# A change to a kernel

A Trainium2 kernel in Tile. Each change is traced through the code before it is run; then its result is given, and at the end why.

## The inputs

From the reference program:

~~~python
D_MODEL = 1024
BATCH = 1
SEQ = 512
DEPTH = 2
CHUNK = 64
PE_DIM = 256
EPS = 1e-6
M_HEADS = 4
M_DK = 256
M_DV = 256
M_QK = M_HEADS * M_DK
M_V = M_HEADS * M_DV
CONV_K = 4
R_HEADS = 4
R_DK = 256
R_DV = 512
R_QK = R_HEADS * R_DK
R_V = R_HEADS * R_DV
ROPE_BASE = 10000.0
D_FF = 4 * D_MODEL
IN_SIZES = (M_QK, M_QK, M_V, M_V, M_HEADS, M_HEADS, R_QK, R_QK, R_V, R_V, D_MODEL, D_MODEL)
N_IN = M_QK * 2 + M_V * 2 + M_HEADS * 2 + R_QK * 2 + R_V * 2 + D_MODEL * 2
F_GATE_OFFSET = M_QK * 2 + M_V * 2 + M_HEADS
kernel_name = "hybrid_mlstm_retention_griffin_block"
_drawn_inputs = setup_inputs
def setup_inputs(seed: int = 0) -> dict:
    key = jax.random.key(seed)
    ks = jax.random.split(key, 24)
    f32 = jnp.float32
    def nrm(k, shape, scale):
        return jax.random.normal(k, shape, f32) * scale
    def gain(k, shape):
        return 1.0 + 0.05 * jax.random.normal(k, shape, f32)
    b_in = nrm(ks[4], (DEPTH, N_IN), 0.02)
    f_bias = jnp.linspace(3.0, 6.0, M_HEADS, dtype=f32)[None, :] + nrm(ks[5], (DEPTH, M_HEADS), 0.1)
    b_in = b_in.at[:, F_GATE_OFFSET:F_GATE_OFFSET + M_HEADS].set(f_bias)
    return {
        "x": nrm(ks[0], (BATCH, SEQ, D_MODEL), 1.0),
        "p": nrm(ks[1], (DEPTH, BATCH, SEQ, PE_DIM), 1.0),
        "norm1_g": gain(ks[2], (DEPTH, D_MODEL)),
        "w_in": nrm(ks[3], (DEPTH, D_MODEL, N_IN), D_MODEL ** -0.5),
        "b_in": b_in,
        "conv_w": nrm(ks[6], (DEPTH, CONV_K, 2 * M_QK), CONV_K ** -0.5),
        "conv_b": nrm(ks[7], (DEPTH, 2 * M_QK), 0.02),
        "m_norm_g": gain(ks[8], (DEPTH, M_V)),
        "r_norm_g": gain(ks[9], (DEPTH, R_V)),
        "w_bm": nrm(ks[10], (DEPTH, M_V, D_MODEL), M_V ** -0.5),
        "w_br": nrm(ks[11], (DEPTH, R_V, D_MODEL), R_V ** -0.5),
        "w_out": nrm(ks[12], (DEPTH, D_MODEL, D_MODEL), D_MODEL ** -0.5),
        "norm2_g": gain(ks[13], (DEPTH, D_MODEL)),
        "w_ff1": nrm(ks[14], (DEPTH, D_MODEL, D_FF), D_MODEL ** -0.5),
        "b_ff1": nrm(ks[15], (DEPTH, D_FF), 0.02),
        "w_ff2": nrm(ks[16], (DEPTH, D_FF, D_MODEL), D_FF ** -0.5),
        "b_ff2": nrm(ks[17], (DEPTH, D_MODEL), 0.02),
        "norm3_g": gain(ks[18], (DEPTH, D_MODEL)),
        "w_pe_gate": nrm(ks[19], (DEPTH, D_MODEL, D_MODEL), D_MODEL ** -0.5),
        "w_pe": nrm(ks[20], (DEPTH, PE_DIM, D_MODEL), PE_DIM ** -0.5),
        "final_g": gain(ks[21], (D_MODEL,)),
    }
def setup_inputs(seed=0):
    import zlib
    import numpy as np
    out = dict(_drawn_inputs(seed))
    spreads = {}
    factors = {'conv_b': 8.0, 'm_norm_g': 3.27, 'r_norm_g': 2.972, 'b_ff2': 3.229, 'norm3_g': 7.145}
    for name, (base, spread) in spreads.items():
        noise = np.random.default_rng([zlib.crc32(name.encode()), seed]).standard_normal(out[name].shape)
        drawn = base * np.exp(spread * noise) if base else spread * noise
        out[name] = __import__('jax').numpy.asarray(drawn.astype(out[name].dtype))
    for name, factor in factors.items():
        out[name] = (out[name] * factor).astype(out[name].dtype)
    return out
~~~

## The kernel

This version passes the check below. Parts that the changes do not touch are left out, as marked.

~~~python
from contextlib import ExitStack
import numpy as np
import concourse.bass as bass
import concourse.tile as tile
from concourse import mybir
F32 = mybir.dt.float32
F32R = mybir.dt.float32r
AF = mybir.ActivationFunctionType
OP = mybir.AluOpType
SYNC = mybir.DependencyInfo(mybir.DependencyClass.Sync, mybir.DependencyReason.DATA)
ORDER = mybir.DependencyInfo(mybir.DependencyClass.NoSync, mybir.DependencyReason.DATA)
P = 128
T = 512
NT = T // P
D = 1024
KT = D // P
L = 2
H = 4
EPS = 1e-6
Q = 512
S = 256
UN = 1024
LOOK = 2
GC = 36
WARM = 20
NTMP = 6
RAWS = 4
PIECES = 3
PAD = 32
STEP = 16
ROOM = 64
LAST = 4
SIGN = (1.0, -1.0)
PLACE = (0, STEP)
SEVEN = [[(0, 1), (0, 2), (1, 0), (1, 1), (1, 2)], [(b, p) for b in (2, 3) for p in range(3)]]
CQ, CK, CV, CO, CI, CF = 0, 1024, 2048, 3072, 4096, 4100
CRQ, CRK, CRV, CRG, CGM, CGR = 4104, 5128, 6152, 8200, 10248, 11272
_B = {}
# ... lines 39 to 44 left out
NB = _nb
def ff_order():
    seq = [("f", 0, p) for p in range(4)]
    for b in range(3):
        seq.append(("f", b + 1, 0))
        seq += [("o", b, p) for p in range(4)]
        seq += [("f", b + 1, p) for p in range(1, 4)]
    return seq, [("o", 3, p) for p in range(4)]
PRODUCTS = {"P1": ("A", 0, 0), "P5": ("A", 1, 4), "P2": ("B", 0, 2), "P6": ("B", 1, 5), "P3": ("C", 0, 6),
            "P7": ("C", 1, 3), "P4": ("D", 0, 1)}
PIECE = {"A": ("B11", "t1"), "B": ("B21", "t2"), "C": ("B22", "t3"), "D": ("t4",)}
LOADS = {True: {"A": ("B11", "t1"), "B": ("B21", "t2"), "C": ("B22", "t3"), "D": ("t4",)},
         False: {"A": ("B11", "t1"), "C": ("B22", "t3"), "B": ("B21",)}}
GIVEN = ("B11", "B12", "B21", "B22")
MADE = {"t1": ("B12", "B11"), "t3": ("B12", "B22"), "t2": ("t1", "B22"), "t4": ("t2", "B21")}
ONCHIP = ('gr', 'rqk1')
PLAIN = {"t1": "B12", "t3": "B12"}
READY = {"P5": 2, "P4": 2, "P1": 2, "P2": 4, "P6": 4, "P3": 4, "P7": 4}
AFTER = {"P7": 5}
PACE = {"T8": 60, "pair": 77, "sums": 48, "VS": 96}
VHEADS = (0, 1, 3)
VORDER = (("P5", 0), ("P1", 0), ("P5", 1), ("P1", 1), ("P2", 0), ("P6", 0), ("P6", 1), ("P2", 1), ("P7", 0), ("P3", 0),
          ("P7", 1), ("P3", 1), ("P4", 0), ("P4", 1))
VPIECE = {x + str(e): tuple((y, e) for y in PIECE[x]) for x in "ABC" for e in range(2)}
VPIECE["D"] = (("t4", 0), ("t4", 1))
def share(u):
    return PACE["VS" if u[0] == "VS" else "T8" if u[0] != "PAIR" else "sums" if in_dram(u[1]) else "pair"]
def due(k):
    return 23.75 * min(k + 4, 330) + 26.25 * max(k - 326, 0)
def in_dram(g):
    return g[1][0] == "f"
def on_chip(g):
    return g[1] in ONCHIP
def made_for(g):
    return tuple(x for x in MADE if (in_dram(g) or x in PLAIN) and not (on_chip(g) and x in PLAIN))
def sum_order(index):
    def each(g, *xs):
        return [(g, x, a, p) for x in xs if x in made_for(g) for a in range(len(MADE[x])) for p in range(index[g])]
    def first(g):
        a, b = (each(g, x) for x in ("t1", "t3"))
        n = index[g]
        return a[:n] + b[:n] + a[n:] + b[n:]
    gs = list(index)
    out = first(gs[0])
    for a, b in zip(gs, gs[1:]):
        x, y = each(a, "t2", "t4"), first(b)
        if index[a] > 2:
            out += x + y
            continue
        for k in range(max(len(x), len(y))):
            out += x[k:k + 1] + y[k:k + 1]
    return out + each(gs[-1], "t2", "t4")
def groups():
    g = {}
    for i in range(L):
        def rqk(h):
            return [("w_in", 0, c + k * 256) for k in (h, h + 1) for c in (CRQ, CRK)]
        def rg(h):
            return [("w_in", 0, CRG + h * 512 + 256 * p) for p in range(4)]
        def rv(h):
            if h in VHEADS:
                g[i, f"fv{h}"] = [("V", 512 * e, CRV + h * 512) for e in range(2)]
        rv(0)
        g[i, "rqk0"] = rqk(0)[:2]
        g[i, "rqk1"] = rqk(0)[2:]
        g[i, "gm"] = [("w_in", 0, CGM + 256 * p) for p in (2, 3)]
        rv(1)
        g[i, "rg0"] = rg(0)
        g[i, "rqk2"] = rqk(2)
        rv(2)
        g[i, "rg2"] = rg(2)
        rv(3)
        g[i, "gr"] = [("w_in", 0, CGR + 256 * p) for p in range(4)]
# ... lines 118 to 122 left out
def unit_list(i):
    u = [("IF",)]
    def t8(w, col, row=0):
        u.append(("T8", w, row, col))
    def v(col):
        h = (col - CRV) // 512
        if h in VHEADS:
            u.append(("VS", (i, f"fv{h}"), 0))
            return
        for k in range(4):
            u.append(("V", k, col))
    def pair(g, p):
        u.append(("PAIR", (i, g), p))
    def mqk(h):
        for d in range(2):
            t8("w_in", CQ + h * 256 + d * P)
        for d in range(2):
            t8("w_in", CK + h * 256 + d * P)
    def mo(h):
        for d in range(2):
            t8("w_in", CO + h * 256 + d * P)
    def rqk(h):
        for a in range(2):
            pair(f"rqk{h}" if h < 2 else "rqk2", h % 2 * 2 * (h > 1) + a)
    def rg(h):
        for a in range(2):
            pair(f"rg{h // 2 * 2}", h % 2 * 2 + a)
    def full(w, col=0, row=0, lo=0, hi=8):
        for c in range(lo, hi):
            t8(w, col + c * P, row)
# ... lines 153 to 175 left out
    v(CRV + 512)
    rg(0)
    rqk(2)
    v(CRV + 1024)
    rg(1)
    rqk(3)
    full("w_br")
    v(CRV + 1536)
    rg(2)
    rg(3)
    for p in range(4):
        pair("gr", p)
        full("w_br", 0, 1024, 2 * p, 2 * p + 2)
    full("w_out")
    def pairs(seq):
        for kind, b, p in seq:
            if kind == "f" and (b, p) in SEVEN[b // 2]:
                pair(f"f{b // 2}", SEVEN[b // 2].index((b, p)))
            elif kind == "f":
                t8("w_ff1", b * 1024 + 256 * p)
                t8("w_ff1", b * 1024 + 256 * p + P)
            else:
                pair(f"ff{b}", p)
# ... lines 199 to 204 left out
def build(ctx, tc, ins, out):
    nc = tc.nc
    ve, ac, gp, te = nc.vector, nc.scalar, nc.gpsimd, nc.tensor
    units = [u for i in range(L) for u in unit_list(i)]
    NU = len(units)
    def pool(name, bufs, **kw):
        return ctx.enter_context(tc.tile_pool(name=name, bufs=bufs, **kw))
    def phase(name, side, bufs=1):
        return tc.alloc_tile_pool(name=name, bufs=bufs, side=side, reuse_waits="tile")
# ... lines 214 to 216 left out
    padp.tile([P, PAD], F32, name="pad")
    wpool = pool("w", PIECES)
    pool("step", 1).tile([P, STEP], F32, name="step")
    dpool = pool("d", 1)
    pool("rest", 1).tile([P, ROOM - STEP], F32, name="rest")
# ... lines 222 to 229 left out
    bc = cpool.tile([P, NB], F32, name="bc")
    nc.scalar.dma_start(bc, ins["vecs"][0])
    gain1 = cpool.tile([P, KT], F32, name="gain1")
    ident = cpool.tile([P, P], F32, name="ident")
    ones_r = cpool.tile([P, P], F32R, name="ones_r")
    ones = ones_r.bitcast(F32)
    gp.memset(ones, 1.0)
    nhalf = cpool.tile([P, NT], F32, name="nhalf")
    gp.memset(nhalf, -0.5)
    def ps(name):
        return psum.tile([P, T], F32, name=name, tag="ps")
    def tmp(name, dt=F32):
        return cur["tmp"].tile([P, T], dt, name=name, tag="t", bufs=cur["ntmp"])
    def split(src, hi_ap, lo_ap):
        a = ac.activation(hi_ap, src, AF.Copy)
        return a, ve.tensor_sub(lo_ap, src, hi_ap.bitcast(F32))
    def in_order(kind, *new):
        for a, b in zip(cur.get(kind, ()), new):
            tc.add_manual_dep(b.ins, a.ins.name, ORDER, reason="order of the weights")
        cur[kind] = new
    def turn(*new):
        for b in new:
            if "turn" in cur:
                tc.add_manual_dep(b.ins, cur["turn"].ins.name, ORDER, reason="order of the pairs")
            cur["turn"] = b
    index, given, sums, k = {}, {}, {}, 0
    for g, v in groups().items():
        index[g] = len(v)
        for x in GIVEN:
            given[g, x] = ins["wpairs"][k:k + len(v)]
            k += len(v)
        for x in made_for(g):
            sums[g, x] = tc.dram_tile([len(v), P, Q], F32, name=f"s{len(index)}{x}")
    def block(g, x):
        return given[g, x] if x in GIVEN else sums[g, x]
    def flat(a):
        return a.rearrange("p q -> (p q)").rearrange("(r w) -> r w", r=P // 2)
    steps = sum_order(index)
    made = {g: 0 for g in index}
    def step():
        g, x, a, p = steps[at["step"]]
        at["step"] += 1
        made[g] += 1
        kw = {"accum_op": OP.add} if a else {}
        dma = gp.dma_start(flat(block(g, x)[p]), flat(block(g, MADE[x][a])[p]), max_dma_last_dim=4096, **kw)
        tc.add_manual_dep(dma.ins, cur["mm"].ins.name, SYNC, reason="pace of the sums")
    def pace(part):
        at["pace"] += part
        while at["step"] < len(steps) and due(at["step"]) <= at["pace"]:
            step()
    def next_unit():
        n = at["unit"]
        at["unit"] += 1
        pace(0 if units[n][0] in ("PAIR", "VS") else share(units[n]) // (2 if units[n][0] == "T8" else 1))
        return n
    order = [(n, x) for n, u in enumerate(units) for x in {"PAIR": PIECE, "VS": VPIECE}.get(u[0], (0,))]
    place = {x: k for k, x in enumerate(order)}
    loads = [(n, x) for n, u in enumerate(units) for x in (LOADS[in_dram(u[1])] if u[0] == "PAIR" else VPIECE if u[0] == "VS" else (0,))]
    raws, pieces = {}, {}
    cur["unsummed"] = set()
    def own_sum(key):
        if key in cur["unsummed"]:
            cur["unsummed"].remove(key)
            r = raws[key]
            turn(ve.tensor_tensor(r[:, Q:2 * Q], r[:, 0:Q], r[:, Q:2 * Q], OP.add))
    room = unit_list(0).index(("T8", "w_out", 0, 0))
    cur["room"], cur["more"] = (), None
    at = {"unit": 0, "pace": 0, "prep": 0, "load": 0, "whole": 0, "step": 0}
    def fill_raws(most=RAWS + 1):
        while at["load"] < len(loads) and len(raws) < most:
            n, x = loads[at["load"]]
            r = None
            if n in cur["room"] and cur["more"] not in raws:
                cur["more"] = n, x
                r = cur["low"].tile([P, UN], F32, name=f"wr{at['load']}", tag="wrx", bufs=1)
            elif len(raws) - (cur["more"] in raws) >= RAWS:
                break
            raws[n, x] = r = r or wpool.tile([P, UN], F32, name=f"wr{at['load']}", tag="wr", bufs=RAWS)
            if x:
                _, g, p = units[n]
                assert made[g] == index[g] * sum(len(MADE[x]) for x in made_for(g)), (g, made[g], at["unit"])
                ys = VPIECE[x] if units[n][0] == "VS" else [(y, p) for y in LOADS[in_dram(g)][x]]
                if on_chip(g):
                    ys = [(PLAIN.get(y, y), e) for y, e in ys]
                    if len(ys) > 1 and x != "D":
                        cur["unsummed"].add((n, x)) if x[0] in "AC" else None
                for k, (y, e) in enumerate(ys):
                    in_order("load", nc.sync.dma_start(r[:, k * Q:(k + 1) * Q], block(g, y)[e]))
            elif units[n][0] == "IF":
                in_order("load", nc.sync.dma_start(r[:, :KT * GC], ins["wif"][n * L // NU]))
            else:
# ... lines 321 to 325 left out
    def prep_next():
        n, x = order[at["prep"]]
        at["prep"] += 1
        fill_raws()
        own_sum((n, x))
        small = x == "D" and units[n][0] == "PAIR"
        w = Q if small else UN
        if n >= NU - LAST:
            out_ = [cur["last"].tile([P, w], F32R, name=f"w{a}{n}_{x}", tag="l", bufs=2 * LAST) for a in "hl"]
        else:
            o = 0 if small else 3 * STEP if units[n][0] == "VS" else PLACE[units[n][0] == "PAIR"]
            t = (dpool.tile([P, 2 * w], F32R, name=f"w{n}_{x}", tag="d") if small else
                 wpool.tile([P, 2 * w + ROOM], F32R, name=f"w{n}_{x}", tag="w"))
            out_ = [t[:, o + a * w:o + (a + 1) * w] for a in range(2)]
        f, l = slice(0, Q), slice(Q, 2 * Q)
        if x in ("B", "C", "D") and not in_dram(units[n][1]):
            b = raws[n, "B"]
            if x == "B":
                turn(ve.tensor_tensor(b[:, l], raws.pop((n, "A"))[:, l], raws[n, "C"][:, f], OP.add))
# ... lines 345 to 347 left out
            if x == "D":
                del raws[n, "B"]
        elif x == "A" and not in_dram(units[n][1]):
            r = raws[n, x]
        else:
            r = raws.pop((n, x))
        if units[n][0] == "IF":
            gp.memset(t[:, 0:2 * w].bitcast(F32), 0.0)
            hi, lo = split(r[:, :KT * GC].rearrange("p (k c) -> p k c", c=GC),
# ... lines 357 to 365 left out
        if n != 1:
            in_order("prep", hi, lo)
            turn(lo)
        pieces[n, x] = out_
        if at["prep"] < len(order):
            own_sum(order[at["prep"]])
    def ready(k):
        while at["prep"] < min(len(order), k + 1):
            prep_next()
    def unit(kind):
        n = next_unit()
        assert units[n][0] == kind, (units[n], kind)
        ready(place[n, 0] + LOOK)
        return units[n], *pieces.pop((n, 0))
    def mm3(o, sh, sl, mh, ml, first, last):
        te.matmul(o, sh, mh, start=first, stop=False)
        te.matmul(o, sh, ml, start=False, stop=False)
        cur["mm"] = te.matmul(o, sl, mh, start=False, stop=last)
    def t8(act, name, at_k=None):
        _, wh, wl = unit("T8")
        o = ps(name)
        for k in range(KT):
            if k == KT // 2:
                pace(PACE["T8"] // 2)
            if at_k and k in at_k:
                at_k[k]()
# ... lines 392 to 396 left out
    def acts(pl, name):
        hi, lo = [], []
        for k in range(KT):
            hi.append(pl.tile([P, T], F32R, name=f"{name}h{k}", tag="ah", bufs=KT))
            lo.append(pl.tile([P, T], F32R, name=f"{name}l{k}", tag="al", bufs=KT))
        return hi, lo
    later, behind = [], []
    def follow():
        fs = behind[:]
        behind.clear()
        for f in fs:
            f()
    def flush(whole=True):
        while later:
            later.pop()()
        while whole and behind:
            follow()
    def run_pair(name, act, done):
        n = next_unit()
        assert units[n][0] == "PAIR", units[n]
        bank = {}
        def product(x):
            w, half, j = PRODUCTS[x]
            pace(share(units[n]) / 7)
            ready(place[n, "A"] + READY[x])
            wh, wl = [a[:, half * Q:(half + 1) * Q] for a in pieces[n, w]]
            b = {"P2": "b", "P5": "c", "P3": "c"}.get(x, "a")
            first = x in ("P1", "P2", "P5")
            if first:
                bank[b] = ps(f"{name}{b}")
            o = bank[b][:, 0:S]
            for k in range(4):
                s = slice(k * P, (k + 1) * P)
                h, l = act[k](j)
                f, e = first and k == 0, k == 3
                te.matmul(o, wh[:, s], h, start=f, stop=False, skip_group_check=True)
                te.matmul(o, wh[:, s], l, start=False, stop=False, skip_group_check=True)
                cur["mm"] = te.matmul(o, wl[:, s], h, start=False, stop=e, skip_group_check=True)
            done(x, o)
            if x in AFTER:
                ready(place[n, "A"] + AFTER[x])
        def last():
            product("P4")
            for w in PIECE:
                del pieces[n, w]
        product("P5")
        product("P1")
        flush(False)
        for x in ("P2", "P6", "P3", "P7"):
            product(x)
            if x in ("P2", "P6"):
                follow()
        later.append(last)
    def pair_tiles(name, act, consume, y=None):
        y = y or [tmp(f"{name}y{d}") for d in range(2)]
        a, b = slice(0, S), slice(S, T)
        def done(x, o):
            if x == "P1":
                ac.activation(y[0][:, b], o, AF.Copy)
            elif x == "P5":
                ac.activation(y[1][:, a], o, AF.Copy)
            elif x == "P2":
                turn(ve.tensor_tensor(y[0][:, b], o, y[0][:, b], OP.add))
            elif x == "P6":
                ac.activation(y[1][:, b], o, AF.Copy)
            elif x == "P3":
                turn(ve.tensor_tensor(y[1][:, b], o, y[1][:, b], OP.add))
            elif x == "P7":
                turn(ve.tensor_tensor(y[1][:, a], o, y[1][:, a], OP.add))
            else:
                ac.activation(y[0][:, a], o, AF.Copy)
                behind.append(lambda: consume(y))
        run_pair(name, act, done)
    def pair_operand(name, st, hi, lo):
        v = st.rearrange("p (q t) -> p q t", t=S)
        ve.tensor_tensor(v[:, 4:8:3, :], v[:, 1:3, :], v[:, 0:1, :].to_broadcast([P, 2, S]), OP.subtract)
        ve.scalar_tensor_tensor(v[:, 5, :], v[:, 7, :], -1.0, v[:, 1, :], OP.mult, OP.subtract)
        ve.scalar_tensor_tensor(v[:, 6, :], v[:, 5, :], -1.0, v[:, 3, :], OP.mult, OP.subtract)
        split(v[:, 7, :], hi[1], lo[1])
        split(st[:, 4 * S:7 * S], hi[0][:, 3 * S:6 * S], lo[0][:, 3 * S:6 * S])
    def pair_quarters(st, hi, lo):
        split(st[:, S:4 * S], hi[0][:, 0:3 * S], lo[0][:, 0:3 * S])
    def operand_sums(name, t, hi, lo, u=None):
        u = u or [tmp(f"{name}u{a}") for a in range(2)]
        a, b = slice(0, S), slice(S, T)
        ve.tensor_tensor(u[0][:, a], t[0][:, b], t[0][:, a], OP.subtract)
        ve.tensor_tensor(u[0][:, b], t[1][:, a], t[0][:, a], OP.subtract)
        ve.scalar_tensor_tensor(u[1][:, a], u[0][:, b], -1.0, t[0][:, b], OP.mult, OP.subtract)
        ve.scalar_tensor_tensor(u[1][:, b], u[1][:, a], -1.0, t[1][:, b], OP.mult, OP.subtract)
        split(u[0][:, b], hi[1], lo[1])
        split(u[0][:, a], hi[0][:, a], lo[0][:, a])
        split(u[1], hi[0][:, S:3 * S], lo[0][:, S:3 * S])
    def paired(pl, name, side, long, n, bufs):
        kinds = [(w, a) for w in ("ms" if side == "left" else "sm") for a in "hl"]
        t = {a: [[], []] for a in "hl"}
        for x in range(n):
            for w, a in kinds:
                if x == 0 and (w, a) == kinds[2]:
                    pl.tile([P, STEP if side == "left" else ROOM - STEP], F32, name=f"{name}gap", tag="gap", bufs=1)
                k = "ms".index(w)
                t[a][k].append(pl.tile([P, S if k else long], F32R, name=f"{name}{w}{a}{x}", tag=w + a, bufs=bufs))
        return [[t[a][0][x], t[a][1][x]] for x in range(n) for a in "hl"]
    def sevenfold(act, sums):
        def parts(k):
            def get(j):
                if j < 3:
                    a, c = ((2 * k, 1), (2 * k + 1, 0), (2 * k + 1, 1))[j]
                    return [t[a][:, c * S:(c + 1) * S] for t in act]
                if j == 4:
                    return [t[1] for t in sums[2 * k:2 * k + 2]]
                c = (0, 0, 1, 2)[j - 3]
                return [t[0][:, c * S:(c + 1) * S] for t in sums[2 * k:2 * k + 2]]
            return get
        return [parts(k) for k in range(4)]
    class Norm:
        def __init__(self, name, i, gain, act=None, j0=0, j1=NT):
            self.name, self.i, self.gain = name, i, gain
            self.n = j1 - j0
            self.s = slice(j0 * P, j1 * P)
            self.half = "2" if j0 else ""
            self.act = act
            self.sum = self.d = None
        def col(self, k):
            o, _ = _B[self.gain]
            return gain1[:, k:k + 1] if self.gain == "g1" and self.i else bc[:, o + k:o + k + 1]
        def tile(self, k, x):
            self.operand(k, x)
            self.square(k, x)
        def operand(self, k, x):
            hi, lo = self.act[0][k], self.act[1][k]
            ac.activation(hi, x, AF.Copy, scale=self.col(k))
            ve.scalar_tensor_tensor(lo, x, self.col(k), hi.bitcast(F32), OP.mult, OP.subtract)
        def square(self, k, x, behind=None, adds=None):
            w = self.n * P
            x = x[:, self.s]
            if self.sum is None:
                pl = cur["last"] if self.half else opool
                sq = pl.tile([P, w if self.half else T], F32, name=f"{self.name}sum", tag="ssum", bufs=1)[:, :w]
# ... lines 535 to 537 left out
            if behind is not None and k:
                tc.add_manual_dep(a.ins, behind.ins.name, ORDER, reason="weights ahead of the norm")
            if self.sum is None:
                self.sum = sq
            elif k == KT - 1 and self.n < NT:
                self.tail = sq
            elif adds is not None:
                adds.append(lambda: ve.tensor_tensor(self.sum, self.sum, sq, OP.add))
            elif k == KT - 1 or behind is not None:
                ve.tensor_tensor(self.sum, self.sum, sq, OP.add)
            else:
                gp.tensor_tensor(self.sum, self.sum, sq, OP.add)
        def finish(self):
            n = self.name
            o = ps(f"{n}ss")
            for t in (self.sum,) if self.n == NT else (self.sum, self.tail):
                for j in range(self.n):
                    te.matmul(o[:, 2 * j:2 * j + 2], t[:, j * P:(j + 1) * P], ones[:, 0:2], start=t is self.sum and j == 0,
                              stop=t is not self.sum or self.n == NT, skip_group_check=True)
            ms = cols.tile([P, NT], F32, name=f"{n}ms", tag="ms")[:, 0:self.n]
            ve.tensor_scalar(ms, o[:, 0:2 * self.n].rearrange("p (j e) -> p j e", e=2)[:, :, 0], 1.0 / D, EPS,
                             OP.mult, OP.add)
            self.c = cols.tile([P, NT], F32, name=f"{n}rc", tag="rc")
            gp.tensor_tensor(self.c[:, 0:self.n], ms, nhalf[:, 0:self.n], OP.pow)
        def diagonals(self):
            n, m = self.name, self.n
            w = m * P
            ch = cols.tile([P, NT], F32R, name=f"{n}ch", tag="den")[:, 0:m]
            cl = cols.tile([P, NT], F32, name=f"{n}cl", tag="hv")[:, 0:m]
# ... lines 567 to 578 left out
        def whole(self):
            if self.d is None:
                self.diagonals()
            n, w = self.name, self.n * P
            self.b = ps(f"{n}rp")[:, :w]
            te.matmul(self.b, ones_r, self.d[0], start=True, stop=False)
            te.matmul(self.b, ones_r, self.d[1], start=False, stop=True)
        def spread(self):
            self.whole()
            o = self.b
            self.b = opool.tile([P, T], F32, name=f"{self.name}rb", tag="rb", bufs=1)
            ac.activation(self.b, o, AF.Copy)
    def bcol(i, n, k):
        o, _ = _B[n]
        return bc[:, o + k:o + k + 1]
# ... lines 594 to 611 left out
    def v_tiles(nm):
        t = [cur["low"].tile([P, NT, 576], F32R, name=f"{nm}v{a}", tag=f"v{a}", bufs=1) for a in "hl"]
        return [[v[:, j, :] for j in range(NT)] for v in t]
    def values7(nm, act, bvt, mid=None):
        n = next_unit()
        assert units[n][0] == "VS", units[n]
        vt = [cur["low"].tile([P, NT, 576], F32R, name=f"{nm}v{a}", tag=f"v{a}", bufs=1) for a in "hl"]
        bank, stage = {}, {}
        def quarter(t, a, d):
            return t[:, 2 * a:2 * a + 2, d * S:(d + 1) * S]
        def done(x, o):
            a, d, op, first = {"P1": (1, 0, OP.add, 1), "P2": (1, 0, OP.add, 0), "P4": (0, 0, OP.add, 1),
                               "P5": (0, 1, OP.subtract, 1), "P7": (0, 1, OP.subtract, 0),
                               "P6": (1, 1, OP.subtract, 1), "P3": (1, 1, OP.subtract, 0)}[x]
            if first:
                stage[a, d] = tmp(f"{nm}q{a}{d}").rearrange("p (t c) -> p t c", c=S)
            v = stage[a, d]
            o = o.rearrange("p (t c) -> p t c", c=S)
            b = bvt[:, d * S:(d + 1) * S].rearrange("p (t c) -> p t c", t=1).to_broadcast([P, 2, S])
            turn(ve.tensor_tensor(v, b if first else v, o, op))
            if x in ("P2", "P7", "P3", "P4"):
                split(v, quarter(vt[0], a, d), quarter(vt[1], a, d))
# ... lines 634 to 686 left out
    def scores(nm, qh, ql, kh, kl, decay):
        flush()
        ph = cur["br"].tile([P, 1280], F32R, name=f"{nm}ph", tag="ph")
        pl = cur["br"].tile([P, 1280], F32R, name=f"{nm}pl", tag="pl")
# ... lines 691 to 705 left out
    def attend(nm, pt, vh, vl, c0, n, num):
        ph, pl, offs = pt
        for j in range(NT):
            o = ps(f"{nm}a{j}")
            for i in range(j + 1):
                s = slice(offs[i] + (j - i) * P, offs[i] + (j - i + 1) * P)
                mm3(o[:, :n], ph[:, s], pl[:, s], vh[i][:, c0:c0 + n], vl[i][:, c0:c0 + n], i == 0, i == j)
            ac.activation(num[:, j, :], o[:, :n], AF.Copy)
            if j == 0:
                flush()
    def head_stats(nm, num, dv):
        st = cols.tile([P, NT, 6], F32, name=f"{nm}st", tag="st")
        mv = cols.tile([P, NT, 2], F32, name=f"{nm}mv", tag="mv")
        for j in range(NT):
            ve.bn_stats(st[:, j, :], num[:, j, 0:dv])
            ve.bn_aggr(mv[:, j, :], st[:, j, :])
        return mv
    def head_scale(nm, num, dv, mv, sc):
        for j in range(NT):
            ve.tensor_scalar(num[:, j, 0:dv], num[:, j, 0:dv], mv[:, j, 0:1], sc[:, j:j + 1], OP.subtract, OP.mult)
    def back(nm, num, v):
        o = ps(f"{nm}t{v}")
        for j in range(NT):
            te.transpose(o[:, j * P:(j + 1) * P], num[:, j, v * P:(v + 1) * P], ident)
        return o
    def gated(nm, o, nrm, func, bias):
        g = tmp(f"{nm}g")
        if nrm:
            ve.tensor_tensor(g[:, :T], o, nrm.b, OP.mult)
            o = g[:, :T]
        ac.activation(g[:, :T], o, func, bias=bias)
        return g
    def gate_out(nm, gs, num, gcols, y, k0):
        for v, g in enumerate(gs):
            o = back(nm, num, v)
            ve.scalar_tensor_tensor(g[:, :T], o, gcols[v], g[:, :T], OP.mult, OP.mult)
            split(g[:, :T], y[0][k0 + v], y[1][k0 + v])
    def gate_rows(i, o, nrm):
        n = f"l{i}g"
        b = bcol(i, "bif", 0)
        F_, I_ = slice(32, 32 + H), slice(0, H)
# ... lines 747 to 775 left out
        rr = cur["br"].tile([P, T], F32R, name=n + "rr", tag="rr")
# ... lines 777 to 779 left out
        c = cur["br"].tile([P, 1280], F32, name=n + "c", tag="ph")
# ... lines 781 to 794 left out
    def gate_cols(i, c, m):
        n = f"l{i}g"
        I_ = slice(0, H)
# ... lines 798 to 802 left out
        ct = cpool.tile([P, 40], F32, name=n + "ct", tag="ct")
        ve.tensor_copy(ct, tp[:, 0:40])
        em = cpool.tile([P, NT, H], F32, name=n + "em", tag="em")
        ac.activation(em, tp[:, 40:56].rearrange("p (j h) -> p j h", h=H), AF.Exp, scale=-1.0)
        return ct, em
    def big(name, dt):
        return [bpool.tile([P, T], dt, name=f"{name}{k}", tag="big", bufs=KT) for k in range(KT)]
# ... lines 810 to 816 left out
    for _ in range(WARM):
# ... lines 818 to 826 left out
    for i in range(L):
# ... lines 828 to 834 left out
        sel = cur["br"].tile([P, H, P], F32R, name=f"l{i}sel", tag="sel")
# ... lines 836 to 842 left out
        negb = cols.tile([P, 16], F32, name=f"l{i}negb", tag="negb")
        gp.tensor_scalar(negb, bc[:, ob:ob + 16], -1.0, None, OP.mult)
        cbp = cols.tile([P, 16], F32, name=f"l{i}cbp", tag="cbp")
# ... lines 846 to 850 left out
        fix = cols.tile([P, 3, 16], F32, name=f"l{i}fix", tag="fix", bufs=1)
# ... lines 852 to 855 left out
        _, wh, wl = unit("IF")
# ... lines 857 to 881 left out
        def qk_tiles(nm):
            t = [[cur["low"].tile([P, T], F32R, name=f"{nm}{a}{b}{d}", tag=f"qk{b}", bufs=4)
                  for b in "hl"] for a in "qk" for d in range(2)]
            return ([t[0][0], t[1][0]], [t[0][1], t[1][1]], [t[2][0], t[3][0]], [t[2][1], t[3][1]])
        def m_qk(h, act, nrm, between=None):
            nm = f"l{i}m{h}"
            qk = qk_tiles(nm)
            for d in range(4):
                o = t8(act, f"{nm}z{d}")
                conv_evac(o, f"{nm}{d}", 8 * (d // 2) + 2 * h + d % 2, qk[2 * (d // 2)][d % 2],
                          qk[2 * (d // 2) + 1][d % 2], d < 2, nrm)
                if between:
                    between(d)
            return qk
        def m_scores(h, qk):
# ... lines 897 to 899 left out
            rb = cur["br"].tile([P, T], F32, name=f"{nm}rb", tag="dec")
            ac.activation(rb, o, AF.Copy)
            def decay(a):
                w = T - a * P
                d = tmp(f"{nm}D{a}")
                x_ = 4 * gblk[a, a] + h
                ve.tensor_scalar(d[:, 0:P], rb[:, a * P:(a + 1) * P], gct[:, x_:x_ + 1], 0.0, OP.add, OP.min)
                ac.activation(d[:, 0:P], d[:, 0:P], AF.Exp)
                for j in range(a + 1, NT):
                    x_ = 4 * gblk[a, j] + h
                    ac.activation(d[:, (j - a) * P:(j - a + 1) * P], rb[:, j * P:(j + 1) * P], AF.Exp,
                                  bias=gct[:, x_:x_ + 1])
                gp.affine_select(d[:, 0:P], d[:, 0:P], [[1, P]], OP.is_ge, 0.0, base=0, channel_multiplier=-1)
                return d[:, :w]
            return scores(nm, qk[0], qk[1], qk[2], qk[3], decay)
        def m_attend(h, pt, vv):
            nm = f"l{i}m{h}"
            num = cur["low"].tile([P, NT, 512], F32, name=f"{nm}num", tag="num")
            num = num.rearrange("p a b -> p (a b)")[:, 0:NT * 258].rearrange("p (j c) -> p j c", c=258)
            attend(nm, pt, vv[0], vv[1], (h % 2) * 258, 258, num)
            q = cols.tile([P, NT], F32, name=f"{nm}q", tag="den")
# ... lines 921 to 926 left out
            hv = cols.tile([P, NT], F32, name=f"{nm}hv", tag="hv")
# ... lines 928 to 931 left out
        def m_gates(h, act, nrm):
            return [gated(f"l{i}m{h}o{v}", t8(act, f"l{i}m{h}o{v}"), nrm, AF.Sigmoid, bcol(i, "bo", 2 * h + v))
                    for v in range(2)]
        def m_back(h, gs, num):
            gate_out(f"l{i}m{h}o", gs, num, [bcol(i, "gmn", 2 * h + v) for v in range(2)], ym, 2 * h)
        def r_qk(h, between=None):
            nm = f"l{i}r{h}"
            qk = qk_tiles(nm)
            def rope(a, bn):
                b = [bcol(i, bn, 2 * h + d) for d in range(2)]
                def consume(y):
                    for d in range(2):
                        u = tmp(f"{nm}{bn}u{d}")
                        w = tmp(f"{nm}{bn}w{d}")
                        ve.scalar_tensor_tensor(u, y[0], b[0], trig[d], OP.add, OP.mult)
                        ve.scalar_tensor_tensor(w, y[1], b[1], trig[1 - d], OP.subtract, OP.mult)
                        ve.tensor_tensor(u, u, w, (OP.add, OP.subtract)[d])
                        split(u, qk[2 * a][d], qk[2 * a + 1][d])
                return consume
            for a, bn in ((0, "brq"), (1, "brk")):
                pair_tiles(f"{nm}{bn}", xs, rope(a, bn))
                if between:
                    between(a)
            return qk
        def r_scores(h, qk):
            dg = cur["br"].tile([P, T], F32, name=f"l{i}r{h}dg", tag="dec")
            nc.scalar.dma_start(dg, ins["decay"][h])
            return scores(f"l{i}r{h}", qk[0], qk[1], qk[2], qk[3], lambda a: dg[:, 0:T - a * P])
        def r_attend(h, pt, vv):
            nm = f"l{i}r{h}"
            num = cur["low"].tile([P, NT, 512], F32, name=f"{nm}num", tag="num")
            attend(nm, pt, vv[0], vv[1], 0, 512, num)
            mv = head_stats(nm, num, 512)
            hv = cols.tile([P, NT], F32, name=f"{nm}hv", tag="hv")
            gp.tensor_scalar(hv, mv[:, :, 1], EPS, None, OP.add)
            gp.tensor_tensor(hv, hv, nhalf, OP.pow)
            behind.append(lambda: head_scale(nm, num, 512, mv, hv))
            return num
        def r_out(h, num, y):
            nm = f"l{i}r{h}o"
            gs = {}
            def gates(w):
                def consume(g):
                    for d in range(2):
                        ac.activation(g[d], g[d], AF.Silu, bias=bcol(i, "brg", 4 * h + 2 * w + d), scale=SIGN[d])
                        gs[2 * w + d] = g[d]
                return consume
            for w in range(2):
                pair_tiles(f"{nm}{w}", xs, gates(w))
            for v in (0, 1, 3, 2):
                if v == 3:
                    flush()
                o = back(nm, num, v)
                ve.scalar_tensor_tensor(gs[v], o, bcol(i, "grn", 4 * h + v), gs[v], OP.mult, OP.mult)
                split(gs[v], y[0][(4 * h) % 8 + v], y[1][(4 * h) % 8 + v])
        def gm_gates(p):
            def consume(g):
                for d in range(2):
                    ac.activation(g[d], g[d], AF.Sigmoid, bias=bcol(i, "bgm", 2 * p + d), scale=SIGN[d])
                    gm[2 * p + d] = g[d]
            pair_tiles(f"l{i}bgm{p}", xs, consume)
        def gm_tile(c, act, nrm):
            g = gated(f"l{i}bgm{c}", t8(act, f"l{i}bgm{c}"), nrm, AF.Sigmoid, bcol(i, "bgm", c))
            nc.scalar.dma_start(gm_dram[i, c], g)
        low = cur["br"].tile([P, KT, T], F32R, name=f"l{i}xnl", tag="xn")
        xn = [None] * KT, [low[:, k, :] for k in range(KT)]
        def xn_tile(k, x=x):
            t = tmp(f"l{i}xnr{k}")
            ve.scalar_tensor_tensor(t, x[k], n1.col(k), n1.b, OP.mult, OP.mult)
            xn[0][k] = bpool.tile([P, T], F32R, name=f"l{i}xnh{k}", tag="big", bufs=KT)
            split(t, xn[0][k], xn[1][k])
        def xs_sums(k):
            t = [tmp(f"l{i}xsr{k}{a}") for a in range(2)]
            for a in range(2):
                ve.tensor_tensor(t[a], *[v[2 * k + a].bitcast(F32) for v in xn], OP.add)
            operand_sums(f"l{i}xs{k}", t, *xs_t[2 * k:2 * k + 2])
        def bias_rows(off):
            return bass.AP(tensor=ins["bv"].tensor, offset=i * 3072 + off, ap=[[0, P], [1, T]])
        def mv_vals(pr, act, rc, mid=None):
            return values(i, f"l{i}m{pr}", act, rc, bias_rows(pr * 512), 2, mid)
        def rv_vals(h, mid=None):
            if h in VHEADS:
                return values7(f"l{i}r{h}", xs, bias_early.pop(h), mid)
            return values(i, f"l{i}r{h}", xn, None, bias_rows(1024 + h * 512), 1, mid)
        bias_early = {}
        def rv_bias(h):
            if h in VHEADS:
                bias_early[h] = tmp(f"l{i}r{h}bv")
                nc.sync.dma_start(bias_early[h], bias_rows(1024 + h * 512))
        ym = acts(cur["br"], f"l{i}ym")
        qk = qk_tiles(f"l{i}m0")
        held = []
        def held_out():
            n1.spread()
            for o_, a in held:
                conv_evac(o_, *a)
        for d in range(4):
            o = t8(xa, f"l{i}m0z{d}", {1: {4: n1.finish}, 2: {2: held_out}}.get(d))
            if d == 2:
                grows, grow_c, grow_m, gblk = gate_rows(i, og, n1)
            a = (f"l{i}m0{d}", 8 * (d // 2) + d % 2, qk[2 * (d // 2)][d % 2], qk[2 * (d // 2) + 1][d % 2], d < 2, n1)
            if d < 2:
                held.append((o, a))
# ... lines 1035 to 1039 left out
        for c in range(2):
            gm_tile(c, xa, n1)
        pt = m_scores(0, qk)
        qk = m_qk(1, xa, n1, xn_tile)
        num = m_attend(0, pt, vv)
        gs = m_gates(0, xa, n1)
# ... lines 1046 to 1051 left out
        xa_pool.release()
        xs_pool = phase(f"xs{i}", act_side)
        xs_t = paired(xs_pool, f"l{i}xs", act_side, 3 * S, KT // 2, KT // 2)
        xs = sevenfold(xn, xs_t)
        pt = m_scores(1, qk)
        qk = m_qk(2, xn, None)
        xs_sums(0)
        num = m_attend(1, pt, vv)
        gs = m_gates(1, xn, None)
        vv = mv_vals(1, xn, None, lambda: m_back(1, gs, num))
        xs_sums(1)
        pt = m_scores(2, qk)
        qk = m_qk(3, xn, None)
        xs_sums(2)
        num = m_attend(2, pt, vv)
# ... lines 1067 to 1069 left out
        xs_sums(3)
        pt = m_scores(3, qk)
        gs = m_gates(3, xn, None)
        rv_bias(0)
        num = m_attend(3, pt, vv)
        vv = rv_vals(0, lambda: m_back(3, gs, num))
        trig = [cur["br"].tile([P, T], F32, name=f"l{i}{n}", tag=g) for n, g in (("cos", "sel"), ("sin", "rr"))]
        for t, n in zip(trig, ("cos", "sin")):
            nc.scalar.dma_start(t, ins[n])
        def bm_tile(c):
            if c < 4:
                gm[c] = tmp(f"l{i}gml{c}")
                nc.scalar.dma_start(gm[c], gm_dram[i, c])
            o = t8(ym, f"l{i}bm{c}")
            g = gm.pop(c)
            ve.tensor_tensor(g, o, g, OP.mult)
            nc.scalar.dma_start(bm_dram[i, c], g)
        for c in range(2):
            bm_tile(c)
        qk = r_qk(0, lambda a: bm_tile(2 + a))
        for p in (2, 3):
            gm_gates(p)
            bm_tile(2 * p)
            bm_tile(2 * p + 1)
        pt = r_scores(0, qk)
        qk = r_qk(1)
        rv_bias(1)
        num = r_attend(0, pt, vv)
        vv = rv_vals(1)
        pt = r_scores(1, qk)
        yr = acts(cur["br"], f"l{i}yr0")
        r_out(0, num, yr)
        num = r_attend(1, pt, vv)
        qk = r_qk(2)
        vv = rv_vals(2)
        pt = r_scores(2, qk)
        r_out(1, num, yr)
        num = r_attend(2, pt, vv)
        qk = r_qk(3)
        for c in range(KT):
            o = t8(yr, f"l{i}br0{c}")
            t = tmp(f"l{i}brs{c}")
            ac.activation(t[:, :T], o, AF.Copy)
            nc.scalar.dma_start(br_dram[i, c], t[:, :T])
            if c == KT - 4:
                rv_bias(3)
        vv = rv_vals(3)
        pt = r_scores(3, qk)
        yr = acts(cur["br"], f"l{i}yr1")
        r_out(2, num, yr)
# ... lines 1120 to 1123 left out
        def gr_gates(p):
            def consume(g):
                for d in range(2):
                    ac.activation(g[d], g[d], AF.Sigmoid, bias=bcol(i, "bgr", 2 * p + d), scale=SIGN[d])
                    gr[2 * p + d] = g[d]
            pair_tiles(f"l{i}gr{p}", xs, consume)
        for c in range(KT):
            if c % 2 == 0:
# ... lines 1132 to 1140 left out
            if c < 4:
                hh = cur["low"].tile([P, T], F32R, name=f"l{i}mh{c}", tag="qkh", bufs=4)
                ll = cur["low"].tile([P, T], F32R, name=f"l{i}ml{c}", tag="qkl", bufs=4)
# ... lines 1144 to 1152 left out
        if i == L - 1:
            x_pool = phase("x", act_side)
            whole = x_pool.tile([P, KT, T], F32, name=f"l{i}x", tag="x")
# ... lines 1156 to 1161 left out
        n2 = Norm(f"l{i}n2", i, "g2", acts(n2_pool, f"l{i}n2") if i < L - 1 else (
            big(f"l{i}n2h", F32R), [n2_pool.tile([P, T], F32R, name=f"l{i}n2l{k}", tag="al", bufs=KT) for k in range(KT)]))
        ns_pool = phase(f"ns{i}", act_side)
        ns = paired(ns_pool, f"l{i}ns", act_side, 3 * S, KT // 2, KT // 2)
        def ns_sums(k, t=None):
            t = t or [tmp(f"l{i}nsr{2 * k + a}") for a in range(2)]
            for a in range(2):
                ac.activation(t[a], x[2 * k + a], AF.Copy, scale=n2.col(2 * k + a))
            operand_sums(f"l{i}ns{k}", t[:2], *ns[2 * k:2 * k + 2], t[2:])
        for c in range(KT):
            o = t8((mh, ml), f"l{i}wo{c}")
            ve.tensor_tensor(x[c], o, x[c], OP.add)
            n2.tile(c, x[c])
# ... lines 1175 to 1181 left out
        def ff1(b, p):
            nm = f"l{i}f{b}{p}"
            hid[b, p] = paired(cur["ff"], nm, ph_side, 6 * S, 1, 5)
            st = cur["ff"].tile([P, 8 * S], F32, name=nm + "st", tag="st", bufs=2)
            def evac(d, o):
                a = st[:, d * T:(d + 1) * T]
                ve.tensor_tensor(a, o, n2.b, OP.mult)
                ac.activation(a, a, AF.Relu, bias=bcol(i, "bf1", 8 * b + 2 * p + d))
                ac.activation(a, a, AF.Square)
            def operand():
                pair_quarters(st, *hid[b, p])
                pair_operand(nm, st, *hid[b, p])
            def consume(y):
                for d in range(2):
                    if d:
                        ve.scalar_tensor_tensor(y[d], y[d], -1.0, n2.b, OP.mult, OP.mult)
                    else:
                        ve.tensor_tensor(y[d], y[d], n2.b, OP.mult)
                    ac.activation(y[d], y[d], AF.Relu, bias=bcol(i, "bf1", 8 * b + 2 * p + d))
                    ac.activation(y[d], y[d], AF.Square)
                behind.append(operand)
# ... lines 1203 to 1206 left out
            if b == 0 and p == 0:
                n2.finish()
                s3 = cur["ff"].tile([P, 8 * S], F32, name=f"l{i}ns3", tag="st", bufs=2)
# ... lines 1210 to 1220 left out
        def tile3(c):
            n3.operand(c, x[c])
            n3.square(c, x[c], adds=adds)
        def add3():
            while adds:
                adds.pop(0)()
        def ff2(b, p):
            started = set()
            def add(q, o, op):
                y = x[2 * p + q // 2][:, (q % 2) * S:(q % 2 + 1) * S]
                if b == 0 and q not in started:
                    started.add(q)
                    turn(ve.scalar_tensor_tensor(y, y, bcol(i, "bf2", 2 * p + q // 2), o, OP.add, op))
                else:
                    turn(ve.tensor_tensor(y, y, o, op))
            def done(x_, o):
                if x_ in ("P1", "P2"):
                    add(1, o, OP.add)
                elif x_ == "P5":
                    add(2, o, OP.subtract)
                elif x_ in ("P6", "P3"):
                    add(3, o, OP.subtract)
                elif x_ == "P7":
                    add(2, o, OP.subtract)
                elif x_ == "P4":
                    add(0, o, OP.add)
                    if b == 3 and p == 3:
                        add3()
                        tile3(6)
                        tile3(7)
                        add3()
                if b == 3 and x_ == "P2":
                    add3()
                if b == 3 and p and x_ in ("P6", "P7"):
                    tile3(2 * p - 2 + (x_ == "P7"))
            def parts(k):
                h, l = hid[b, k]
                c = (0, 1, 2, 3, None, 4, 5)
                return lambda j: [t[1] if j == 4 else t[0][:, c[j] * S:(c[j] + 1) * S] for t in (h, l)]
            run_pair(f"l{i}o{b}{p}", [parts(k) for k in range(4)], done)
        first, rest = ff_order()
        for kind, b, p in first:
# ... lines 1263 to 1265 left out
            if (b, p) == (3, 1):
                pth, ptl = [cur["ff"].tile([P, 2, T], F32R, name=f"l{i}pt{a}", tag=f"m{a}", bufs=5) for a in "hl"]
# ... lines 1268 to 1276 left out
        pe = n3_pool.tile([P, KT, T], F32, name=f"l{i}pe", tag="pe")
# ... lines 1278 to 1285 left out
        for _, b, p in rest:
# ... lines 1287 to 1297 left out
        def pe_evac(o, c, s, nn):
            w = s.stop - s.start
            t = tmp(f"l{i}pgt{c}_{s.start}")[:, :w]
            ve.tensor_tensor(t, o[:, :w], n3.b[:, s], OP.mult)
            ac.activation(t, t, AF.Sigmoid)
            ve.tensor_tensor(t, t, pe[:, c, s], OP.mult)
            ve.tensor_tensor(x[c][:, s], x[c][:, s], t, OP.add)
            for n in nn:
                if last:
                    n.square(c, x[c])
                else:
                    n.tile(c, x[c])
# ... lines 1310 to 1328 left out
    def final(n, c0, c1):
        v = whole[:, c0:c1, n.s]
        ve.tensor_tensor(v, v, n.b.rearrange("p (a t) -> p a t", a=1).to_broadcast([P, c1 - c0, n.n * P]), OP.mult)
        nc.sync.dma_start(out[0].rearrange("(c p t) -> p c t", p=P, t=n.n * P)[:, c0:c1], v)
    def turned(o, c):
        for j in range(2):
            te.transpose(o[j][c // 4][:, c % 4 * P:(c % 4 + 1) * P], x[c][:, (2 + j) * P:(3 + j) * P], ident)
# ... lines 1336 to 1379 left out
    def put(x):
        k = x.shape[0] // P
        blocks.append(x.reshape(k, P, -1).transpose(1, 0, 2).reshape(P, -1))
# ... lines 1383 to 1396 left out
def _pack_gates(a):
    z = np.zeros((L, D, GC), np.float32)
    z[:, :, 0:H] = a["w_in"][:, :, CI:CI + H]
    z[:, :, 32:32 + H] = a["w_in"][:, :, CF:CF + H]
    return np.ascontiguousarray(z.reshape(L, KT, P, GC).transpose(0, 2, 1, 3).reshape(L, P, KT * GC))
def _pack_pairs(a):
    out = []
    for (i, _), g in groups().items():
        w = np.stack([a["w_in"][i, r:r + D // 2, c:c + T].reshape(2, 2, P, 2, S) if n == "V" else
                      a[n][i, r:r + D, c:c + 2 * P].reshape(4, 2, P, 2, P) for n, r, c in g])
        b = {(k, m): w[:, :, k, :, m].transpose(0, 2, 1, 3).reshape(-1, P, Q) for k in range(2) for m in range(2)}
        out += [b[int(x[1]) - 1, int(x[2]) - 1] for x in GIVEN]
    return np.ascontiguousarray(np.concatenate(out))
# ... lines 1410 to 1412 left out
        def put(n, x, off=0):
            o, _ = _B[n]
            x = x.reshape(-1, P).T
            v[i, :, o + off:o + off + x.shape[1]] = x
# ... lines 1417 to 1435 left out
        o, _ = _B["bif"]
# ... lines 1437 to 1439 left out
def _tables():
    inv = (10000.0 ** (-np.arange(0, 256, 2) / 256.0)).astype(np.float32)
    ang = np.arange(T, dtype=np.float32)[:, None] * inv[None, :]
    cos = np.ascontiguousarray(np.cos(ang).T.astype(np.float32))
    sin = np.ascontiguousarray(np.sin(ang).T.astype(np.float32))
    lg = np.log(np.float32(1.0) - np.exp2(np.float32(-5.0) - np.arange(H, dtype=np.float32))).astype(np.float32)
    df = np.arange(T)[None, :] - np.arange(P)[:, None]
    dec = np.stack([np.where(df >= 0, np.exp(np.maximum(df, 0) * np.float64(g)) / 16.0, 0.0) for g in lg])
    sel = np.zeros((H, H, P), np.float32)
    for h in range(H):
        sel[h, h, :] = 1.0
    return cos, sin, dec.astype(np.float32), sel
def kernel(**inputs):
# ... lines 1453 to 1455 left out
    cos, sin, dec, sel = _tables()
# ... lines 1457 to 1468 left out
    aps = {n: nc.dram_tensor(n, v.shape, mybir.dt.from_np(v.dtype), kind="ExternalInput").ap()
           for n, v in arrays.items()}
    out = nc.dram_tensor("out", (2, T * D // 2), F32, kind="ExternalOutput").ap()
# ... lines 1472 to 1478 left out
~~~

## The check

Each version is built for the chip and then run in the instruction-level simulator with its race detector on. The run must end, and the outputs must be finite and agree with the reference within bounds. A version can fail by a data race, a semaphore race, a deadlock, NaN or inf, wrong values, a read of memory that it has not written, or a refusal by the build. The simulator fills memory that was never written with NaN and refuses most reads of bytes that still belong to an earlier tile. Tile gives a tile its slot at its first write; tiles of one tag take their slots in the order in which the code first writes them, while other ready work may be reordered; a deadlock over slots is found when the kernel is built. The race detector takes semaphore waits and drains, with what follows from them, as order. Queue order serves between TensorE's matmuls and transposes, except in the row-tile case below; on another engine it does not order a compute instruction's write after an earlier compute instruction's read, whatever the distance. It also counts as data races, when nothing orders them, two engines on one PSUM bank and 32-partition quadrant, reads included; two matmuls from different row tiles of one tiling mode into one bank and quadrant; and two Pool instructions in which different Q7 cores both read or both write the same 16 partitions, the cores being counted from each operand's start partition. A wait on an engine's compute instruction covers its earlier compute instructions. Most reads of SBUF or PSUM bytes last written under another tensor's name are refused, padding included.

## Change 1, to the kernel above

~~~diff
--- before.py
+++ after.py
@@ -62,7 +62,7 @@
 READY = {"P5": 2, "P4": 2, "P1": 2, "P2": 4, "P6": 4, "P3": 4, "P7": 4}
 AFTER = {"P7": 5}
 PACE = {"T8": 60, "pair": 77, "sums": 48, "VS": 96}
-VHEADS = (0, 1, 3)
+VHEADS = (0, 1, 2, 3)
 VORDER = (("P5", 0), ("P1", 0), ("P5", 1), ("P1", 1), ("P2", 0), ("P6", 0), ("P6", 1), ("P2", 1), ("P7", 0), ("P3", 0),
           ("P7", 1), ("P3", 1), ("P4", 0), ("P4", 1))
 VPIECE = {x + str(e): tuple((y, e) for y in PIECE[x]) for x in "ABC" for e in range(2)}
@@ -70,7 +70,7 @@
 def share(u):
     return PACE["VS" if u[0] == "VS" else "T8" if u[0] != "PAIR" else "sums" if in_dram(u[1]) else "pair"]
 def due(k):
-    return 23.75 * min(k + 4, 330) + 26.25 * max(k - 326, 0)
+    return 22 * min(k + 4, 347) + 25 * max(k - 343, 0)
 def in_dram(g):
     return g[1][0] == "f"
 def on_chip(g):
@@ -1100,7 +1100,7 @@
         yr = acts(cur["br"], f"l{i}yr0")
         r_out(0, num, yr)
         num = r_attend(1, pt, vv)
-        qk = r_qk(2)
+        qk = r_qk(2, lambda a: rv_bias(2) if a == 0 else None)
         vv = rv_vals(2)
         pt = r_scores(2, qk)
         r_out(1, num, yr)
~~~

### Trace

1. The hunks.
   - `VHEADS` gains 2. This adds group `fv2` per layer, turns the four `V` units of head 2 into one `VS` unit, and makes `rv_vals(2)` pop `bias_early[2]` and call `values7`.
   - `due` gets slopes 22 and 25 with the bend at step 343, which changes when the sum DMAs are issued.
   - `r_qk(2, lambda a: rv_bias(2) if a == 0 else None)` calls `rv_bias(2)` between the two pairs. It allocates one more `tmp` (tag `t`, [P, 512] F32), filled by a sync DMA.

2. Do the new unit and its data agree? `groups` calls `rv(2)` after `rqk2`, giving two `("V", 512*e, CRV+1024)` entries. `build` and `_pack_pairs` both walk `groups()`, so `wpairs` and its offsets stay in step. `v(CRV + 1024)` appends one `VS`, and `values7` takes exactly one through `next_unit`. `_pack_units` is left out, as is part of `values7`; the printed parts agree.

3. Is the bias present at the pop? `rv_bias(2)` passes `h in VHEADS`, and stores and fills the tile before `rv_vals(2)`. No KeyError follows, and the bytes are written under that name.

4. Are the `fv2` sums issued before the load assert? Each `fv` group has 16 steps: t1, t3, t2 and t4, two parts each, two entries.
   - Steps up to `fv2` are fv0 16, rqk0 8, gm 8, fv1 16, rg0 16, rqk2 16, then fv2's 16 interleaved with 8 of rg2's. The last index is 103, and `due(103)` = 22·107 = 2354.
   - Pace before that unit is about 45 T8-class units at 60 (2700), two VS (192) and ten pairs at 77 (770), near 3660. A lookahead of a few loads does not use up 1300.

5. The layer end. Steps per layer are 64 fv + 64 plain + 40 + 48 + 128 = 344, counting four `ff` groups of four (their lines are left out). `due(343)` = 22·347 = 7634, against 23.75·330 + 26.25 = 7864 for the old last step 327. Pace drops by 240 − 96 = 144 while the due value drops by 230. The margin does not shrink there.

6. How many slots of tag `t` does the new position need? The tag has `bufs=cur["ntmp"]`; the printed constant is `NTMP = 6`, though its assignment to `cur` is not printed. Before `r_qk(2)`, `r_out(0)` and `r_attend(1)` have flushed, so old gate tiles are not pending.
   - Pair a=0 (`brq`): `P1` writes y[0] and `P5` writes y[1], which takes 2 slots. Its `P4` waits in `later`, so `consume` has not run.
   - `between(0)`: `rv_bias(2)` writes the bias tile, 3 slots. Its readers are in `values7`, after both pairs.
   - Pair a=1 (`brk`): `product("P5")` and `product("P1")` write its y tiles, 5 slots. `flush(False)` runs the first pair's `P4`, which puts `consume` in `behind`.
   - After `P2`, `follow()` runs the rope of pair 0, d = 0: `u` is written, 6 slots. Then `w` is written from `y[1]` and needs a seventh.

7. Can any of the six be free by then? The first pair's `y[0]` and `y[1]` are read again at d = 1, after this `w`. The bias waits for `values7`. The second pair's y tiles wait for their own `P4` and rope. `u` waits for `ve.tensor_tensor(u, u, w, ...)`, which needs `w`. None can be released before `w` is written, so the wait is circular.

8. Does the earlier code reach this count? Without the bias tile the same point needs 2 + 2 + u + w = 6, which exactly fills `NTMP`. `rv_bias(1)` comes after `r_qk(1)`, where only the second pair's two y tiles are pending: 2 + bias + u + w = 5. `rv_bias(3)` falls in the `br` loop with no pair overlap. `bm_tile` inside `r_qk(0)` sends its tile out by DMA at once, and that tile does not wait for later code. Only the new position holds a bias tile across two overlapping pairs.

9. Could reordering help? Tiles of one tag are first written in code order, so `w` cannot be passed over, and its predecessors' last reads depend on it.

10. Weighing: data, pacing and bias order hold on the printed lines. The slot demand of seven against six is certain on every schedule if `cur["ntmp"]` is `NTMP` in this phase, and it would be met while the kernel is built. The forecast is a deadlock over the `t` slots.

Verdict before the run: it deadlocks (chance of passing: 21 in 100).

### Result

The version deadlocked.

~~~text
DeadlockException: Deadlock detected!
Tile l0x0_7981 (needed by I-7989, InstDMACopy from kernel.py::1160) is waiting for a slot of tag 'big' of pool 'big' (bufs=8); all of that tag's slots are held by l0xnh0_1024, l0xnh1_1073, l0xnh2_1122, l0xnh3_1170, l0xnh4_1308, l0xnh5_1350, l0xnh6_1371, l0xnh7_1376.
Tile l0r3dg_6460 (needed by I-6461, InstDMACopy from kernel.py::958) is waiting for a slot of tag 'dec' of pool 'br0' (bufs=1); all of that tag's slots are held by l0r2dg_5272.
Tile l0r2brqw0_4950 (needed by I-4952, InstTensorScalarPtr from kernel.py::947) is waiting for a slot of tag 't' of pool 'low0' (bufs=6); all of that tag's slots are held by l0r2brky0_4871, l0r2brky1_4872, l0r2brqu0_4949, l0r2brqy0_4757, l0r2brqy1_4758, l0r2bv_4869.
Tile wr98_5138 (needed by I-5139, InstDMACopy from kernel.py::317) is waiting for a slot of tag 'wr' of pool 'w' (bufs=4); all of that tag's slots are held by wr93_4929, wr94_5003, wr96_5058, wr97_5107.
Tile w57_C1_5140 (needed by I-5141, InstActivation from kernel.py::244) is waiting for a slot of tag 'w' of pool 'w' (bufs=3); all of that tag's slots are held by w57_B0_5015, w57_B1_5061, w57_C0_5110.
If the tiles on a line above must be live at the same time, raise bufs= for their tag or give some of them another tag.
  line 1472, in kernel: with tile.TileContext(nc) as tc:
~~~

## Trying a fix

Steps 6 to 8 found it: `l0r2brqw0` is the seventh tile, and the `brq` and `brk` y tiles, `l0r2brqu0` and `l0r2bv` hold the six. The bias must start after `r_qk(2)`; a `flush()` ahead of it also ends the second rope before `values7` takes stage tiles.

~~~diff
--- before.py
+++ after.py
@@ -1101,5 +1101,7 @@
         r_out(0, num, yr)
         num = r_attend(1, pt, vv)
-        qk = r_qk(2, lambda a: rv_bias(2) if a == 0 else None)
+        qk = r_qk(2)
+        flush()
+        rv_bias(2)
         vv = rv_vals(2)
         pt = r_scores(2, qk)
~~~

Inside `r_qk(2)` the demand returns to six. After `flush()` every y, u and w tile has had its last reader in the code, so the bias can take a freed slot, and `values7` adds at most four stage tiles to it. The `P4` now runs before the values unit and moves the pace slightly. The remaining risk lies in left-out lines of `values7` and in faults over `w`, `wr` or the sums that the first deadlock hid. Chance of passing: 80 in 100.

The patched version passed the check.

The run confirms that the later bias write with its `flush()` keeps all four heads in `VHEADS` and the new `due`, in the simulator and not on a chip. The patch cures the fault for the check. "The bias must start after" is too strong: a larger `bufs` is another way if the memory has room for it, which was not tried. The `flush()` puts the last `P4` and its rope ahead of `values7` in the code. Where `values7` would flush them itself is left out, and the need for this `flush()` was not tested alone.

## Why change 1 failed

The rule is that a tile takes its slot at its first write and keeps it until its last use, read or write; first writes of one tag follow the code. It comes from the way Tile allots slots, and the message bears it out. Before the change, no bias tile for head 2 was made inside `r_qk(2)`, so the first rope's peak inside `r_qk(2)` filled the six slots exactly.

On a chip. The build stops while the instructions are being ordered, so no program exists and nothing reaches a chip.

The trace in hindsight. Steps 6 and 7 decided it. Step 4 miscounts: it says "The last index is 103": 80 steps precede `fv2`, its first eight are 80 to 87, and its other eight alternate with `rg2`'s from 88, so its last is 102 and `due(102)` = 22·106 = 2332. The margin conclusion is unaffected. The result settles the doubt left in step 10: the pool has `bufs=6`. Step 4's count of T8-class units, step 5's `ff` groups and step 8's view of the `br` loop rest on left-out lines. The patched version keeps four `VS` heads and the new `due`, so its pass shows that this pacing satisfies the load assert in that version, though not how wide the margin is.

To carry over. When a change adds a tile or moves its first write, count the tiles of its tag that must be live together at the peak, including tiles whose readers come later, and compare with `bufs`. Here the peak lies in a deferred consumer.
